# A change to a kernel

A Trainium2 kernel in raw Bass. Each change is traced through the code before it is run; then its result is given, and at the end why.

## The inputs

From the reference program:

~~~python
D_MODEL = 1024
BATCH = 1
SEQ = 256
DEPTH = 1
MEM_LEN = 256
HEAD_DIM = 64
MIX_WIDTH = D_MODEL
DA_WIDTH = MIX_WIDTH // 2
SB_WIDTH = MIX_WIDTH - DA_WIDTH
DA_HEADS = DA_WIDTH // (2 * HEAD_DIM)
DA_V = 2 * HEAD_DIM
SB_HEADS = SB_WIDTH // HEAD_DIM
DA_Q_COLS = DA_HEADS * 2 * HEAD_DIM
DA_K_COLS = DA_HEADS * 2 * HEAD_DIM
DA_V_COLS = DA_HEADS * DA_V
SB_COLS = SB_HEADS * HEAD_DIM
IN_COLS = DA_Q_COLS + DA_K_COLS + DA_V_COLS + 3 * SB_COLS
ROT_DIM = HEAD_DIM // 4
ROPE_THETA = 500000.0
X_HEADS = 4
X_HEAD_DIM = D_MODEL // X_HEADS
D_FF = 4 * D_MODEL
Q_BLOCK = 128
EPS = 1e-6
ROPE_THETA_2 = 10000.0
NORM_EPS = 1e-6
NEG = -1e30
NSA_HEADS = 12
NSA_KV_GROUPS = 3
NSA_HPG = NSA_HEADS // NSA_KV_GROUPS
CMP_BLOCK = 32
CMP_STRIDE = 16
CMP_HIDDEN = 256
SLC_BLOCK = 64
SLC_TOPK = 16
WIN_SIZE = 512
SLC_Q_BLOCK = 64
WIN_Q_BLOCK = 128
DIL_PAIRS = ((128, 1), (512, 4), (2048, 16))
DIL_GROUPS = len(DIL_PAIRS)
DIL_HPG = 4
DIL_HEADS = DIL_GROUPS * DIL_HPG
def setup_inputs(seed=0):
    out = dict(first_inputs(seed))
    for name, value in second_inputs(seed + 1).items():
        if name != "x":
            out[name + "_2"] = value
    return out
def setup_inputs(seed=0):
    import zlib
    import numpy as np
    out = dict(_drawn_inputs(seed))
    spreads = {}
    factors = {'lambda_k1': 3.127,
     'lambda_q2': 3.306,
     'g_subln': 4.834,
     'g_cross': 8.0,
     'g_mem': 8.0,
     'g_mlp': 3.211,
     'norm1_g_2': 7.557,
     'q_norm_a_2': 8.0,
     'k_norm_cmp_2': 8.0,
     'k_norm_slc_2': 8.0,
     'k_norm_win_2': 8.0,
     'cmp_k_pos_2': 5.913,
     'q_norm_b_2': 8.0,
     'k_norm_b_2': 8.0,
     'norm2_g_2': 8.825,
     'cmp_v_pos_2': 6.064}
    for name, (base, spread) in spreads.items():
        noise = np.random.default_rng([zlib.crc32(name.encode()), seed]).standard_normal(out[name].shape)
        drawn = base * np.exp(spread * noise) if base else spread * noise
        out[name] = __import__('jax').numpy.asarray(drawn.astype(out[name].dtype))
    for name, factor in factors.items():
        out[name] = (out[name] * factor).astype(out[name].dtype)
    return out
~~~

## The kernel

This version passes the check below. Parts that the changes do not touch are left out, as marked.

~~~python
import math
from contextlib import ExitStack
import numpy as np
import concourse.bass as bass
from concourse import mybir
D = 1024
S = 256
P = 128
NT = S // P
KT = D // P
HD = 64
EPS = 1e-6
# ... lines 13 to 58 left out
def build(nc, a, out):
# ... lines 60 to 62 left out
    with ctx:
# ... lines 64 to 72 left out
        xn = sb("xn", [P, NT, D])
        h = sb("h", [P, NT, D])
        gbuf = [sb(f"gain{i}", [P, D]) for i in range(2)]
# ... lines 76 to 87 left out
        def bank(b, n=1):
            return PS[:, 512 * b:512 * (b + n)]
# ... lines 90 to 126 left out
        sqb = xn[:, :, :].rearrange("p t c -> p (t c)")[:, 0:1536]
# ... lines 128 to 189 left out
        hg_ready, hg_var, h_scaled = sem("hg_ready"), sem("hg_var"), sem("h_scaled")
# ... lines 191 to 197 left out
        xn_ready = sem("xn_ready")
# ... lines 199 to 242 left out
        res_done = sem("res_done")
# ... lines 244 to 278 left out
        IN2 = len(strips)
# ... lines 280 to 304 left out
        W1_PARTS = [(kT.rearrange("p (k n) -> p k n", n=256), "cmp_k_w1_2", 8, 6),
# ... lines 306 to 309 left out
                    (xn[:, 1, 512:1024].rearrange("p (k n) -> p k n", n=256), "cmp_v_w1_2", 14, 2)]
# ... lines 311 to 450 left out
        def _(sp):
# ... lines 452 to 510 left out
            for b in range(4):
                t, c = b % 2, slice(512 * (b // 2), 512 * (b // 2) + 512)
                sp.wait_ge(res_done, b + 1)
                sp.dma_start(out[0, P * t:P * t + P, c], h[:, t, c]).then_inc(out_stored, 16)
            sp.wait_ge(out_stored, 64)
        @block.gpsimd
        def _(pool):
            cs2 = cst[:, C_CS2:C_CS2 + 64].rearrange("p (t f) -> p t f", t=NT)
            sn2 = cst[:, C_SN2:C_SN2 + 64].rearrange("p (t f) -> p t f", t=NT)
            nsn2 = cst[:, C_NSN2:C_NSN2 + 64].rearrange("p (t f) -> p t f", t=NT)
            def head_tables(i):
                G = nc.gpsimd
                T1, T2 = T12[i % 2]
                g = gq[:, 64 * i:64 * i + 64]
                t1 = T1.rearrange("p (t h f) -> p t h f", t=NT, h=2)
                t2 = T2.rearrange("p (t h f) -> p t h f", t=NT, h=2)
                if i >= 2:
                    pool.wait_ge(hn_done, i - 1)
                else:
                    pool.wait_ge(cst_loaded, 16)
                    pool.wait_ge(misc_loaded, 11 * 16)
                    pool.wait_ge(a_lo, 3)
                G.tensor_tensor(t1, cs2.unsqueeze(2).broadcast_to([P, NT, 2, 32]),
                                g.rearrange("p (h f) -> p h f", h=2).unsqueeze(1).broadcast_to([P, NT, 2, 32]), ALU.mult)
                G.tensor_tensor(t2[:, :, 0], nsn2, g[:, 32:64].unsqueeze(1).broadcast_to([P, NT, 32]), ALU.mult)
                G.tensor_tensor(t2[:, :, 1], sn2, g[:, 0:32].unsqueeze(1).broadcast_to([P, NT, 32]),
                                ALU.mult).then_inc(tables_ready, 1)
            for s in range(NS):
                if s in TABLES_AT:
                    for i in TABLES_AT[s]:
                        head_tables(i)
                if s == IN2 + 13:
                    pool.wait_ge(dl_weights, 1)
                    for t in range(NT):
                        o = u2[:, t, 512:1280].rearrange("p (s c) -> p s c", c=64)
                        G = nc.gpsimd
                        G.tensor_tensor(o, o, dl[1][:, 12 * t:12 * t + 12].unsqueeze(2).broadcast_to([P, 12, 64]),
                                        ALU.mult).then_inc(pool_step, 1)
                        pool.wait_ge(pool_step, 2 * t + 1)
                        G.tensor_tensor(u2[:, t, 512:768], u2[:, t, 512:768], u2[:, t, 768:1024],
                                        ALU.add).then_inc(pool_step, 1)
                        pool.wait_ge(pool_step, 2 * t + 2)
                        G.tensor_tensor(xn[:, t, 768:1024], u2[:, t, 512:768], u2[:, t, 1024:1280],
                                        ALU.add).then_inc(dl_mixed, 1)
                for q, n in enumerate(half_of[s]):
                    parts = pieces(s, q, halves[n][1])
                    if s == 0:
                        continue
                    if (s, q) in LO_SHARED:
                        parts = [(0, 1024)]
                    for i, (c0, c1) in enumerate(parts):
                        pool.wait_ge(hi_done, HI_COUNT[s, q, i])
                        size = 2048 if MLP1 + 2 <= s < IN2 or s >= MLP2 + 2 else 512
                        for d0 in range(c0, c1, size):
                            d1 = min(d0 + size, c1)
                            x = nc.gpsimd.tensor_tensor(LO[s % 2][:, 2048 * q + d0:2048 * q + d1], RAW[n % 3][:, d0:d1],
                                                        HI[s % 2][:, 2048 * q + d0:2048 * q + d1].bitcast(f32),
                                                        ALU.subtract)
                        if i == len(parts) - 1:
                            x.then_inc(lo_done, 1)
        @block.scalar
        def _(act):
            chain = [0]
            def link(ins):
# ... lines 575 to 586 stand in the diff
            strip_n = [0]
            def hi(s, part=None, piece=None):
                assert s == strip_n[0]
                strip_n[0] += part != 0
                for q, n in enumerate(half_of[s]):
                    if part is not None and q != part:
                        continue
                    if s >= 2:
                        weights_free(act, s - 2, q)
                    for i, (c0, c1) in enumerate(pieces(s, q, halves[n][1])):
                        if piece is not None and i != piece:
                            continue
                        if i == 0 and n == 2:
                            act.wait_ge(raw_part[2], 16)
                        else:
                            raw_wait(act, n)
                        nc.scalar.activation(HI[s % 2][:, 2048 * q + c0:2048 * q + c1], RAW[n % 3][:, c0:c1],
                                             ACT.Copy).then_inc(hi_done, 1)
            tb = [0]
            fill = [0]
            def fill_hi(b0=0, b1=4):
                buf, done = FILLS[fill[0]]
                act.wait_ge(strip_done, done)
                for b in range(b0, b1):
                    t, kh = b % 2, b // 2
                    act.wait_ge(tb_done, tb[0] + 1)
                    dst = XH[buf][:, 1024 * kh:1024 * kh + 1024].rearrange("p (k u) -> p k u", u=S)
                    src = bank(tb_at(tb[0])).rearrange("p (k u) -> p k u", u=P)
                    nc.scalar.activation(dst[:, :, P * t:P * t + P], src, ACT.Copy).then_inc(tb_hi, 1)
                    tb[0] += 1
                fill[0] += b1 == 4
            def fill_hi_between(s, stats=lambda: None):
                fill_hi(0, 2)
                hi(s, 0)
                fill_hi(2, 4)
                stats()
                hi(s, 1)
            def row_stats(i, src, ready):
                act.wait_ge(src_ready, ready)
                norm_stats(i, src)
            def exps(n):
                u = units[n]
                dn, nm = den_of(n)
                act.wait_ge(mx_done, n + 1)
                if n >= 2:
                    act.wait_ge(tr_done, n - 1)
                last = len(u["segs"]) - 1
                sc, per = scores_of(n), (last + 1) // 2
                for i in range(last + 1):
                    c = slice(u["w"] * i, u["w"] * i + u["w"])
                    dst = u["pr"][n % 2][:, c]
                    if u["kind"] == "diff" and i // per == 1:
                        dst = sc[:, 1, i % per, :]
                    x = nc.scalar.activation(dst, sc[:, i // per, i % per, :], ACT.Exp,
                                             bias=nm[:, i // per, i % per:i % per + 1],
                                             accum_out=dn[:, i // per, i % per:i % per + 1])
                    if i == last:
                        x.then_inc(ex_done, 1)
            act.wait_ge(rope_arg, 1)
            nc.scalar.activation(lame[:, 0:1], eps, ACT.Sin)
            def split(buf, src, k0):
                for k in range(k0, k0 + 4):
                    c = slice(S * k, S * k + S)
                    nc.scalar.activation(XH[buf][:, c], src[:, c], ACT.Copy,
                                         scale=gT[:, KT * buf + k:KT * buf + k + 1]).then_inc(split_hi, 1)
            act.wait_ge(gT_loaded, 16)
            act.wait_ge(xT_loaded[0], 16)
            split(0, xT, 0)
            def first_hi(n, i):
                if i == 0:
                    act.wait_ge(raw_part[n], 16)
                else:
                    raw_wait(act, n)
                nc.scalar.activation(HI[0][:, 2048 * n + 1024 * i:2048 * n + 1024 * i + 1024],
                                     RAW[n][:, 1024 * i:1024 * i + 1024], ACT.Copy).then_inc(hi_done, 1)
            first_hi(0, 1)
            act.wait_ge(xT_loaded[1], 16)
            split(0, xT, 4)
            first_hi(1, 0)
            first_hi(1, 1)
            strip_n[0] = 1
            hi(1, 0)
            act.wait_ge(rope_arg, 2)
# ... lines 670 to 678 stand in the diff
            split(1, memT, 4)
            hi(4, 0)
            act.wait_ge(mem_loaded, 16)
            norm_stats(1, memx)
            hi(4, 1)
            act.wait_ge(lam_arg, 1)
            nc.scalar.activation(lame, lams, ACT.Exp).then_inc(lam_exp, 1)
            tb[0] += 4
            hi(5)
            hi(6)
            hi(7)
            for n in range(U_X):
                exps(n)
                if n >= 4:
                    hi(8, n - 4)
            def sb_to_hi(half):
                act.wait_ge(z_pv, 2 * half + 2)
                nc.scalar.activation(sb_cols(XH, half), bank(2), ACT.Copy).then_inc(sb_hi, 1)
            def ya_to_hi(t):
                act.wait_ge(ya_done, t + 1)
                nc.scalar.activation(ya_cols(XH, t), ya_tile, ACT.Copy, scale=gsub).then_inc(ya_hi, 1)
            hi(9)
            for half in range(2):
                js = (2 * half, 2 * half + 1)
                if half == 1:
                    sb_to_hi(0)
                for j in js:
                    act.wait_ge(z_done, j + 1)
                    if j >= 2:
                        act.wait_ge(z_cum, j - 1)
                    link(nc.scalar.activation(wide(sbz[j % 2]), z_bank(j), ACT.Abs))
                if half == 1:
                    ya_to_hi(0)
                for j in js:
                    link(nc.scalar.activation(sbz[j % 2], sbz[j % 2], ACT.Exp, scale=-1.0))
                for j in js:
                    nc.scalar.activation(sbz[j % 2], sbz[j % 2], ACT.Ln, bias=1.0).then_inc(z_ln, 1)
                if half == 0:
                    act.wait_ge(sub_sq, 1)
                    link(nc.scalar.activation(y0_s, ss_s, ACT.Ln, scale=1.0 / P, bias=eps))
                if half == 0:
                    for j in js:
                        act.wait_ge(z_sp, j + 1)
                        nc.scalar.activation(XH[0][:, 768 * j:768 * j + 768], sbz[j], ACT.Copy).then_inc(z_hi, 1)
                    nc.scalar.activation(y0_s, y0_s, ACT.Exp, scale=-0.5).then_inc(sub_y0, 1)
                else:
                    ya_to_hi(1)
                for j in js:
                    act.wait_ge(z_cum, j + 1)
                    if j >= 2:
                        act.wait_ge(z_pv, j - 1)
                    nc.scalar.activation(wide(sba[j % 2]), z_bank(j), ACT.Exp).then_inc(z_at, 1)
                if half == 0:
                    hi(10)
                else:
                    sb_to_hi(1)
                    hi(11)
            hi(12)
            fill_hi_between(13, lambda: row_stats(2, h, 1))
            def cross_exps(n):
                act.wait_ge(mx_done, n + 1)
# ... lines 740 to 899 left out
        def _(dve):
# ... lines 901 to 904 left out
            def link(ins):
                chain[0] += 1
                ins.then_inc(dve_step, 1)
                dve.wait_ge(dve_step, chain[0])
# ... lines 909 to 913 left out
            def newton(r, ss, y0, width):
# ... lines 915 to 917 left out
                if n <= 3:
                    cols = [(m[:, i:i + 1], q[:, i:i + 1], r[:, i:i + 1], ss[:, i:i + 1], y0[:, i:i + 1])
                            for i in range(n)]
                    for mi, qi, ri, si, yi in cols:
                        V.tensor_scalar(mi, si, 1.0 / width, EPS, ALU.mult, ALU.add).then_inc(dve_step, 1)
                        V.tensor_scalar(qi, yi, yi, -0.5, ALU.mult, ALU.mult).then_inc(dve_step, 1)
                    chain[0] += 2 * n
                    for mi, qi, ri, si, yi in cols:
                        dve.wait_ge(dve_step, chain[0])
                        V.tensor_scalar(qi, qi, mi, 1.5, ALU.mult, ALU.add).then_inc(dve_step, 1)
# ... lines 928 to 932 left out
                    dve.wait_ge(dve_step, chain[0])
                    return
                V.tensor_scalar(m, ss, 1.0 / width, EPS, ALU.mult, ALU.add).then_inc(dve_step, 1)
                chain[0] += 1
                link(V.scalar_tensor_tensor(q, y0, -0.5, y0, ALU.mult, ALU.mult))
                link(V.tensor_tensor(q, q, m, ALU.mult))
                link(V.scalar_tensor_tensor(r, q, 1.5, y0, ALU.add, ALU.mult))
            def bc(ap, shape):
                return ap.broadcast_to(shape)
            tb = [0]
            fill = [0]
            def split_x(buf, src, k0=0, k1=KT):
                for k in range(k0, k1):
                    c = slice(S * k, S * k + S)
                    dve.wait_ge(split_hi, KT * buf + k + 1)
                    V.scalar_tensor_tensor(XL[buf][:, c], src[:, c], gT[:, KT * buf + k:KT * buf + k + 1],
                                           XH[buf][:, c].bitcast(f32), ALU.mult, ALU.subtract).then_inc(split_lo, 1)
            def fill_lo_block(b):
                buf, done = FILLS[fill[0]]
                dve.wait_ge(strip_done, done)
                t, kh = b % 2, b // 2
                dve.wait_ge(tb_hi, 4 * fill[0] + b + 1)
                c = slice(1024 * kh, 1024 * kh + 1024)
                dst = XL[buf][:, c].rearrange("p (k u) -> p k u", u=S)[:, :, P * t:P * t + P]
                sub = XH[buf][:, c].bitcast(f32).rearrange("p (k u) -> p k u", u=S)[:, :, P * t:P * t + P]
                src = bank(tb_at(tb[0])).rearrange("p (k u) -> p k u", u=P)
                V.tensor_tensor(dst, src, sub, ALU.subtract).then_inc(tb_evac, 1)
                tb[0] += 1
                fill[0] += b == 3
            def tb_take(fn, last=None):
                dve.wait_ge(tb_done, tb[0] + 1)
                fn(bank(tb_at(tb[0]))).then_inc(tb_evac, 1)
                tb[0] += 1
                dve.wait_ge(tb_evac, tb[0])
            def evac(s, dst, scale=None, rows=None, rb=False, rB=rB):
                d = strips[s]
                dve.wait_ge(strip_done, s + 1)
                src = bank(d["pair"], 2)
                if d["mode"] == "tok":
                    src = src.rearrange("p (t c) -> p t c", t=NT)[:, :, 0:d["w"]]
                if rows is not None:
                    V.tensor_tensor(dst, src, bc(rows.unsqueeze(2), [P, NT, d["w"]]), ALU.mult).then_inc(evac_done, 1)
                elif rb:
                    V.scalar_tensor_tensor(dst.rearrange("p (c u) -> p c u", u=S),
                                           src.rearrange("p (c u) -> p c u", u=S), scale,
                                           bc(rB.unsqueeze(1), [P, 4, S]), ALU.mult, ALU.mult).then_inc(evac_done, 1)
                elif scale is None:
                    V.tensor_copy(dst, src).then_inc(evac_done, 1)
                else:
                    V.tensor_scalar(dst, src, scale, None, ALU.mult).then_inc(evac_done, 1)
                dve.wait_ge(evac_done, d["evac"])
            def bank_wait(r, b):
                if b < 3:
                    dve.wait_ge(bank_done, 3 * r + b + 1)
                else:
                    dve.wait_ge(strip_done, BANKED[r] + 1)
            def scaled_copy(b):
                t, c = b % 2, slice(512 * (b // 2), 512 * (b // 2) + 512)
                V.tensor_tensor(hg[:, t, c], h[:, t, c], gbuf[0][:, c], ALU.mult).then_inc(hg_ready, 1)
            def residual(s, gain):
                r = BANKED.index(s)
# ... lines 994 to 1007 stand in the diff
                    signal(evac_done, 1)
                    signal(src_ready, 1)
                    fill_lo_block(3)
            def row_scale(i):
                dve.wait_ge(norm_sq, i + 1)
                newton(rstd_n[:, 2 * i:2 * i + 2], ss_n[:, 2 * i:2 * i + 2], y0_n[:, 2 * i:2 * i + 2], D)
            def rstd_diagonal(i):
                for t in range(NT):
                    x = V.tensor_scalar(diag[:, P * t:P * t + P], ident, rstd_n[:, 2 * i + t:2 * i + t + 1], None,
                                        ALU.mult)
                    x.then_inc(diag_ready, 1)
            def take_rstd(dst, rB=rB):
                bcasts[0] += 1
                dve.wait_ge(rb_done, bcasts[0])
                V.tensor_scalar(rB, dst[:, 0:S], -1.0, None, ALU.mult).then_inc(rb_taken, 1)
                dve.wait_ge(rb_taken, bcasts[0])
            def broadcast_rstd(i, dst, rB=rB):
                rstd_diagonal(i)
                take_rstd(dst, rB)
            V.memset(idle_in[:, :], 0.0).then_inc(idle_ready, 1)
            V.memset(eps, EPS).then_inc(rope_arg, 1)
            dve.wait_ge(rope_arg, 1)
            dve.wait_ge(gT_loaded, 16)
            link(V.tensor_copy(posf, posi))
            base = rp[:, 0:32].rearrange("p (s t f) -> p s t f", s=2, t=NT)
            for sc in range(2):
                link(V.tensor_tensor(base[:, sc], bc(posf.unsqueeze(2), [P, NT, 8]),
                                     bc(inv_f.unsqueeze(1), [P, NT, 8]), ALU.mult))
                link(V.tensor_scalar(rn[:, 16 * sc:16 * sc + 16], rp[:, 16 * sc:16 * sc + 16],
                                     1.0 / (2 * math.pi), 0.25 * sc, ALU.mult, ALU.add))
            link(V.tensor_scalar(rn, rn, BIG, -BIG, ALU.add, ALU.add))
            cur = rp[:, 0:32]
            for piece in TWO_PI:
                link(V.scalar_tensor_tensor(ang, rn, -piece, cur, ALU.mult, ALU.add))
                cur = ang
            link(V.tensor_scalar(ang[:, 16:32], ang[:, 16:32], math.pi / 2, None, ALU.add))
            V.tensor_scalar(ang, ang, PI_LOW, -PI_LOW, ALU.min, ALU.max).then_inc(rope_arg, 1)
            def lo_part(s, q, i):
                c0 = 2048 * q + 1024 * i
                n = 2 * s + q
                if (s, q, i) == (0, 0, 0):
                    dve.wait_ge(hi_first, 1)
                else:
                    dve.wait_ge(hi_done, HI_COUNT[s, q, min(i, len(pieces(s, q, 2)) - 1)])
                V.tensor_tensor(LO[s % 2][:, c0:c0 + 1024], RAW[n % 3][:, 1024 * i:1024 * i + 1024],
                                HI[s % 2][:, c0:c0 + 1024].bitcast(f32), ALU.subtract).then_inc(lo_first, 1)
            dve.wait_ge(raw_part[0], 16)
            V.tensor_copy(HI[0][:, 0:1024], RAW[0][:, 0:1024]).then_inc(hi_first, 1)
            dve.wait_ge(xT_loaded[0], 16)
            split_x(0, xT, 0, 4)
            signal(norm_used, 2)
            lo_part(0, 0, 0)
            lo_part(0, 0, 1)
            dve.wait_ge(xT_loaded[1], 16)
            split_x(0, xT, 4, 8)
            lo_part(0, 1, 0)
            lo_part(0, 1, 1)
            lo_part(1, 0, 1)
            row_scale(0)
            lo_part(2, 0, 1)
            evac(0, u_qa, rows=rstd_n[:, 0:2])
            evac(1, u_ka, rows=rstd_n[:, 0:2])
            lo_part(2, 1, 1)
            def rope1(u):
# ... lines 1072 to 1082 left out
                V.tensor_tensor(x2, tmp[2], tmp[3], ALU.add).then_inc(qk_ready, 1)
# ... lines 1084 to 1092 left out
            V.tensor_reduce(lams, lamp.rearrange("p (a c) -> p a c", a=2), AX.X, ALU.add).then_inc(lam_arg, 1)
# ... lines 1094 to 1096 left out
                for b in range(2):
                    tb_take(lambda src: V.tensor_scalar(dst[:, 512 * b:512 * b + 512], src, scale, None, ALU.mult))
            dve.wait_ge(msk_loaded, 16)
            V.tensor_copy(mbf[:, P:], msk).then_inc(masks_ready, 1)
            V.tensor_copy(identb, ident).then_inc(masks_ready, 1)
            dve.wait_ge(memT_loaded, 16)
            split_x(1, memT, 0, 4)
            evac(4, ksT, 1.0, rb=True)
            row_scale(1)
            split_x(1, memT, 4, 8)
            broadcast_rstd(1, bank(7), rBm)
            evac(5, u_vs, rows=rstd_n[:, 0:2])
            def unit_loop(n0, n1, post, hook, early=lambda i: None):
                for i in range(n0, n1 + 2):
                    if i < n1:
                        u = units[i]
                        dve.wait_ge(sc_done, i + 1)
                        V.tensor_reduce(den_of(i)[1], scores_of(i), AX.X, ALU.max, negate=True).then_inc(mx_done, 1)
                    if n0 <= i - 1 < n1:
                        u = units[i - 1]
                        if u["kind"] == "diff":
                            combine(i - 1, u)
                        early(i)
                        dve.wait_ge(tr_done, i)
                        if i - 1 >= 2:
                            dve.wait_ge(pv_done, i - 2)
                        c = slice(0, P * u["blocks"])
                        V.tensor_copy(u["pr"][2 + (i - 1) % 2][:, c], bank(6)[:, c]).then_inc(pt_done, 1)
                    if i - 2 >= n0:
                        dve.wait_ge(pv_done, i - 1)
                        post(i - 2, units[i - 2])
                    hook(i)
            def combine(n, u):
                dve.wait_ge(ex_done, n + 1)
                nh, w = len(u["hs"]), u["w"]
                dn = den_of(n)[0]
                p = u["pr"][n % 2]
                link(V.reciprocal(coef[:, 0:nh], dn[:, 1]))
                for s in range(nh):
                    V.tensor_scalar(coef[:, 2 + s:3 + s], coef[:, s:s + 1], nlam, dn[:, 0, s:s + 1],
                                    ALU.mult, ALU.mult).then_inc(dve_step, 1)
                chain[0] += nh
                dve.wait_ge(dve_step, chain[0])
                for s in range(nh):
                    p0, p1 = p[:, w * s:w * s + w], scores_of(n)[:, 1, s, :]
                    x = V.scalar_tensor_tensor(p0, p1, coef[:, 2 + s:3 + s], p0, ALU.mult, ALU.add)
                x.then_inc(diff_done, 1)
                dve.wait_ge(diff_done, n + 1)
            def post_diff(n, u):
                nh = len(u["hs"])
                dn = den_of(n)[0]
                link(V.reciprocal(dn[:, 1], dn[:, 0]))
                y = xn[:, u["t"], P * u["hs"][0]:P * u["hs"][0] + P * nh].rearrange("p (h d) -> p h d", d=P)
                V.tensor_tensor(y, bank(7)[:, 0:P * nh].rearrange("p (h d) -> p h d", d=P),
                                bc(dn[:, 1].unsqueeze(2), [P, nh, P]), ALU.mult).then_inc(ya_part, 1)
                dve.wait_ge(ya_part, n + 1)
                for s in range(nh):
                    c = 512 * u["t"] + P * (u["hs"][0] + s)
                    x = V.scalar_tensor_tensor(sq1[:, c:c + P], bank(7)[:, P * s:P * s + P], dn[:, 1, s:s + 1],
                                               y[:, s], ALU.mult, ALU.mult)
                x.then_inc(post_done, 1)
                dve.wait_ge(post_done, n + 1)
# ... lines 1159 to 1165 stand in the diff
                    evac(7, kmT[:, 1024:2048], 1.0, rb=True, rB=rBm)
            dve.wait_ge(misc_loaded, 11 * 16)
            link(V.tensor_scalar(gsub, gsub, 1.0 - LAM_INIT, None, ALU.mult))
            dve.wait_ge(lam_exp, 1)
            link(V.tensor_tensor(nlam, lame[:, 1:2], lame[:, 0:1], ALU.subtract))
            link(V.tensor_scalar(nlam, nlam, -LAM_INIT, None, ALU.add))
            unit_loop(0, U_X, post_diff, hook_diff, early_diff)
            ya = xn[:, :, 0:512]
            V.tensor_reduce(ss_s, sq1.rearrange("p (s c) -> p s c", c=P), AX.X, ALU.add).then_inc(sub_sq, 1)
            def sub_norm():
                dve.wait_ge(sub_y0, 1)
                newton(rs_s, ss_s, y0_s, P)
                yv = ya.rearrange("p t (h c) -> p t h c", c=P)
                rv = rs_s.rearrange("p (t h) -> p t h", t=NT)
                V.tensor_tensor(yv, yv, bc(rv.unsqueeze(3), [P, NT, 4, P]), ALU.mult).then_inc(ya_ready, 1)
            def ya_to_lo(t):
                dve.wait_ge(ya_hi, t + 1)
                V.scalar_tensor_tensor(ya_cols(XL, t), ya_tile, gsub, ya_cols(XH, t).bitcast(f32),
                                       ALU.mult, ALU.subtract).then_inc(ya_lo, 1)
            def sb_to_lo(half):
                dve.wait_ge(sb_hi, half + 1)
                V.tensor_tensor(sb_cols(XL, half), bank(2), sb_cols(XH, half).bitcast(f32),
                                ALU.subtract).then_inc(sb_lo, 1)
            for half in range(2):
                if half == 1:
                    sb_to_lo(0)
                    ya_to_lo(0)
                for j in (2 * half, 2 * half + 1):
                    dve.wait_ge(z_ln, j + 1)
                    V.scalar_tensor_tensor(wide(sbz[j % 2]), z_bank(j), 0.0, wide(sbz[j % 2]),
                                           ALU.max, ALU.add).then_inc(z_sp, 1)
                if half == 0:
                    for j in range(2):
                        dve.wait_ge(z_hi, j + 1)
                        c = slice(768 * j, 768 * j + 768)
                        V.tensor_tensor(XL[0][:, c], sbz[j], XH[0][:, c].bitcast(f32), ALU.subtract).then_inc(z_lo, 1)
                    sub_norm()
                else:
                    ya_to_lo(1)
                evac(8 + half, vm[:, :, 512 * half:512 * half + 512], rows=rstd_n[:, 2:4])
            sb_to_lo(1)
            residual(11, gbuf[0])
            signal(norm_used, 1)
            row_scale(2)
            broadcast_rstd(2, bank(7))
            evac(12, qxT[:, 0:1024], 0.0625, rb=True)
            def cross_max(n):
                dve.wait_ge(sc_done, n + 1)
                V.tensor_reduce(nmx[:, 4 * n:4 * n + 2], cross_scores(n), AX.X, ALU.max, negate=True).then_inc(mx_done, 1)
            def cross_den(n):
                dve.wait_ge(ex_done, n + 1)
                V.reciprocal(den[:, 4 * n:4 * n + 2], den[:, 4 * n:4 * n + 2]).then_inc(xden_done, 1)
            def cross_columns(n):
                dve.wait_ge(tr_done, n + 1)
                dve.wait_ge(pv_done, n - 1)
                V.tensor_copy(pr1[2 + n % 2], bank(6)).then_inc(pt_done, 1)
            def cross_lo(n):
                dve.wait_ge(xo_hi, n - U_X + 1)
                V.tensor_tensor(cross_out(XL, n), bank(7), cross_out(XH, n).bitcast(f32),
                                ALU.subtract).then_inc(post_done, 1)
            cross_max(U_X)
            cross_den(U_X)
# ... lines 1228 to 1291 left out
            for t in range(NT):
                V.tensor_scalar(m4[:, t:t + 1], ss_n[:, 8 + t:9 + t], 1.0 / D, EPS, ALU.mult, ALU.add).then_inc(dve_step, 1)
# ... lines 1294 to 1299 left out
            for t in range(NT):
                V.tensor_scalar(v5[:, t:t + 1], ss_n[:, 10 + t:11 + t], 1.0 / D, t_nr2[:, t:t + 1],
                                ALU.mult, ALU.add).then_inc(hg_var, 1)
# ... lines 1303 to 1309 left out
            for mi, qi, yi, ri in cols:
                V.tensor_scalar(qi, qi, mi, 1.5, ALU.mult, ALU.add).then_inc(dve_step, 1)
# ... lines 1312 to 1319 left out
            def head_norm(i, col, heads, outs):
# ... lines 1321 to 1329 left out
                V.tensor_reduce(ss_h[:, 0:2 * heads], sqb[:, 0:n].rearrange("p (s c) -> p s c", c=HD),
                                AX.X, ALU.add).then_inc(hn_ss, 1)
# ... lines 1332 to 1336 left out
                link(V.tensor_tensor(va, va, vb, ALU.add))
# ... lines 1338 to 1348 left out
            def key_norms():
# ... lines 1350 to 1363 left out
                V.tensor_reduce(ss_h[:, 0:12], vb.rearrange("p (s c) -> p s c", c=HD), AX.X, ALU.add).then_inc(hn_ss, 2)
# ... lines 1365 to 1372 left out
                link(V.tensor_tensor(va, va, vb.rearrange("p (a c) -> p a c", c=384), ALU.add))
# ... lines 1374 to 1418 left out
            V.tensor_tensor(hx4, src[:, :, 16:112].rearrange("p h (v m) -> p h v m", v=2),
                            bc(p4.unsqueeze(3), [P, 2, 2, 48]), ALU.add).then_inc(tb_evac, 1)
# ... lines 1421 to 1423 left out
            V.scalar_tensor_tensor(hu, hu, 1.0, hx, ALU.add, ALU.mult).then_inc(ge_arg, 1)
# ... lines 1425 to 1441 left out
            V.tensor_reduce(ss_h[0:15, 0:3], ksq.rearrange("p (g c) -> p g c", g=3), AX.X, ALU.add).then_inc(kc_ss, 1)
# ... lines 1443 to 1449 left out
            link(V.tensor_tensor(kva, kva, kvb, ALU.add))
# ... lines 1451 to 1472 left out
            tb_take(lambda src: V.tensor_tensor(
                s4, src[:, 0:384].rearrange("p (t m c) -> p t m c", t=NT, m=12)[:, :, :, 0:15],
                bc(cma.unsqueeze(2), [P, NT, 12, CMP_N]), ALU.add))
# ... lines 1476 to 1480 left out
            link(V.tensor_reduce(cden, s3, AX.X, ALU.add))
# ... lines 1482 to 1495 left out
            for b in range(3):
                t, c = divmod(512 * b, 768)
                if c + 512 <= 768:
                    tb_take(lambda src: V.tensor_copy(xn[:, t, c:c + 512], src))
                else:
                    dve.wait_ge(tb_done, tb[0] + 1)
                    src = bank(tb_at(tb[0]))
                    link(V.tensor_copy(xn[:, t, c:768], src[:, 0:768 - c]))
                    V.tensor_copy(xn[:, t + 1, 0:c + 512 - 768], src[:, 768 - c:512]).then_inc(tb_evac, 1)
# ... lines 1505 to 1508 left out
            def post_nsa(n, u):
# ... lines 1510 to 1515 left out
                y = xn[:, t, 64 * h0:64 * h0 + 128].rearrange("p (m c) -> p m c", c=64)
                if nb == 1:
# ... lines 1518 to 1522 left out
                    for m in range(2):
                        x = V.scalar_tensor_tensor(y[:, m], values_of(n)[:, 64 * m:64 * m + 64], coef[:, m:m + 1],
                                                   y[:, m], ALU.mult, ALU.add)
# ... lines 1526 to 1536 left out
                for b in range(nb):
                    link(V.tensor_tensor(y, y, wv[:, :, b], ALU.add))
# ... lines 1539 to 1562 left out
            def dilation_weights():
                dve.wait_ge(dl_exp, 1)
                link(V.tensor_reduce(d8v[1], lse.rearrange("p t g i -> p t i g"), AX.X, ALU.add))
# ... lines 1566 to 1568 left out
            def hook2(i):
# ... lines 1570 to 1576 left out
                if i == U_N + 16:
                    signal(xn_ready, 2)
                if i == NU:
                    dve.wait_ge(dl_mixed, 2)
                    signal(xn_ready, 1)
# ... lines 1582 to 1587 left out
            signal(xn_ready, 1)
# ... lines 1589 to 1591 left out
            for b in range(4):
# ... lines 1593 to 1598 left out
                V.tensor_tensor(xn[:, t, c], bank(b), gb, ALU.add).then_inc(xn_ready, 1)
# ... lines 1600 to 1609 left out
        def _(pe):
# ... lines 1611 to 1704 left out
            def fill_block(b):
                t, kh = b % 2, b // 2
                pe.wait_ge(xn_ready, 4 * fills[0] + b + 1)
                dst = tb_bank()
                for q in range(4):
                    c = P * (4 * kh + q)
                    last = T.transpose(dst[:, P * q:P * q + P], xn[:, t, c:c + P], ident)
# ... lines 1712 to 1901 left out
            for half in range(2):
# ... lines 1903 to 1908 left out
                else:
                    pe.wait_ge(ya_ready, 1)
                    for t in range(NT):
# ... lines 1912 to 1914 left out
                        for q in range(4):
                            last = T.transpose(ya_tile[:, q, :], xn[:, t, P * q:P * q + P], ident)
# ... lines 1917 to 2004 left out
            raw_wait(pe, RAW_W1)
            w1 = [[RAW[RAW_W1 % 3][:, 256 * k:256 * k + 256] for k in range(8)], []]
            for place, name, _, nk in W1_PARTS:
                w1[name == "cmp_v_w1_2"] += [place[:, k, :] for k in range(nk)]
            for k in range(16):
                for kv in range(2):
                    c = 144 * (k % 8) + 64 * kv + k // 8
                    last = T.matmul(dst[64 * kv:64 * kv + 64, 0:256], kcx[:, c:c + 64], w1[kv][k],
                                    start=k == 0, stop=k == 15)
                    if k == 7 and kv == 0:
                        last.then_inc(raw_used, 1)
            last.then_inc(tb_done, 1)
            strip(IN2 + 5, 0, 8)
            pe.wait_ge(kc_ready, 1)
            dst = tb_bank()
            for half in range(2):
                last = T.transpose(dst[:, P * half:P * half + P], hrow[:, P * half:P * half + P], ident)
            last.then_inc(tb_done, 1)
            strip(IN2 + 5, 8)
            pe.wait_ge(hid_ready, 1)
            dst = tb_bank()
            for kv in range(2):
                for g in range(3):
                    for i in range(1 if kv == 0 else 4):
                        o = dst[32 * i:32 * i + 15, 256 * kv + 64 * g:256 * kv + 64 * g + 64]
                        for half in range(2):
                            c = 96 * half + 48 * kv + 16 * g
                            last = T.matmul(o, hx[:, c:c + 15], w2sb[:, kv, half, :], start=half == 0, stop=half == 1)
            last.then_inc(tb_done, 1)
            pe.wait_ge(hn_done, 3)
            kd = [b.rearrange("p (t g c) -> p t g c", t=NT, g=3) for b in kdup]
            head_T(lambda pair, t: kd[pair // 3][:, t, pair % 3, :], 6)
            strip(IN2 + 6, 0, 10)
            pe.wait_ge(kc_ready, 2)
            dst = tb_bank()
            for g in range(3):
                last = T.transpose(dst[:, 16 * g:16 * g + 15], kcd[:, P * g:P * g + P], ident[0:15, 0:15])
            last.then_inc(tb_done, 1)
            strip(IN2 + 6, 10)
            pe.wait_ge(kc_ready, 3)
            dst = tb_bank()
            for t in range(NT):
                for pair in range(6):
                    c = 16 * (12 * t + 2 * pair)
                    last = T.matmul(dst[:, c:c + 32], qT[:, 256 * pair + P * t:256 * pair + P * t + P],
                                    kcB[:, 32 * (pair // 2):32 * (pair // 2) + 32], start=True, stop=True)
            last.then_inc(tb_done, 1)
            strip(IN2 + 7)
            strip(IN2 + 8)
            pe.wait_ge(hn_done, 4)
            head_T(lambda pair, t: u2[:, t, QB + P * pair:QB + P * pair + P], 6)
            pe.wait_ge(pc_ready, 1)
            for lo4, hi4 in ((0, 4), (4, 6)):
                dst = tb_bank()
                for q in range(lo4, hi4):
                    last = T.transpose(dst[:, P * (q - lo4):P * (q - lo4) + P], pc[:, P * q:P * q + P], ident)
                last.then_inc(tb_done, 1)
            strip(IN2 + 9)
            pe.wait_ge(pc_ready, 2)
            dsts = [tb_bank() for _ in range(3)]
            for b, dst in enumerate(dsts):
                for q in (2 * b, 2 * b + 1):
# ... lines 2067 to 2076 stand in the diff
                if k == 0:
                    pe.wait_ge(evac_act, 3)
                if k < 13:
                    strip(IN2 + 11, 16 * k // 13, 16 * (k + 1) // 13)
                    if k == 0:
                        pe.wait_ge(evac_act, 4)
                elif 13 <= k < 27:
                    strip(IN2 + 12, 16 * (k - 13) // 14, 16 * (k - 12) // 14)
                elif k == 27:
                    assert tb[0] == TB_Y2, tb[0]
                    fill_block(0)
                    fill_block(1)
            unit_loop(U_A, NU, hook2)
            strip(IN2 + 13, 0, 4, {0: tb[0] - 1, 2: tb[0]})
            fill_block(2)
            strip(IN2 + 13, 4, 8)
            pe.wait_ge(post_done, NU)
            fill_block(3)
            strip(IN2 + 13, 8)
            pe.wait_ge(tb_evac, tb[0])
            last_strip(IN2 + 14)
            strip(IN2 + 15, 0, 4, {0: tb[0] - 1, 2: tb[0]}, evac_wait=False)
            fill_block(2)
            strip(IN2 + 15, 4, 6)
            fill_block(3)
            strip(IN2 + 15, 6)
            pe.wait_ge(tb_evac, tb[0])
            last_strip(IN2 + 16)
            mlp_products(MLP2, NS)
def _pieces():
    rest, out = 2 * math.pi, []
    for bits in (8, 9, 9):
        e = math.floor(math.log2(rest))
        q = 2.0 ** (e - bits + 1)
        p = math.floor(rest / q) * q
        out.append(p)
        rest -= p
    return out + [float(np.float32(rest))]
TWO_PI = _pieces()
PI_LOW = float(np.nextafter(np.float32(math.pi), np.float32(0)))
TB_Y2 = 41
TB_W2 = 25
_INS = ["x", "mem", "g_mix", "w_in", "lambda_q1", "lambda_k1", "lambda_q2", "lambda_k2",
        "g_subln", "w_out", "g_cross", "g_mem", "w_xq", "w_xkv", "w_xo", "g_mlp", "w_up", "w_down",
        "g_final", "norm1_g_2", "w_in_2", "q_norm_a_2", "k_norm_cmp_2", "k_norm_slc_2", "k_norm_win_2",
        "cmp_k_pos_2", "cmp_k_w1_2", "cmp_k_w2_2", "cmp_v_pos_2", "cmp_v_w1_2", "cmp_v_w2_2",
        "q_norm_b_2", "k_norm_b_2", "w_o_a_2", "w_o_b_2", "w_out_2", "norm2_g_2", "w_up_2", "w_down_2"]
def kernel(**inputs):
    import numpy as _np
    import concourse.bacc as _bacc
    from concourse import mybir as _mybir
    from concourse.bass_utils import run_bass_kernel_spmd as _run
    nc = _bacc.Bacc("TRN2", target_bir_lowering=False, num_devices=1, dynamic_dma_scratch_size=1024)
    arrays, aps = {}, {}
    for name in _INS:
        v = _np.ascontiguousarray(inputs[name])
        arrays[f"in_{name}"] = v
        aps[name] = nc.dram_tensor(f"in_{name}", v.shape, _mybir.dt.from_np(v.dtype), kind="ExternalInput").ap()
    for name in ("x", "mem"):
        v = _np.asarray(inputs[name])[0].T.reshape(KT, P, S).transpose(1, 0, 2).reshape(P, KT * S)
        arrays[f"in_{name}T"] = _np.ascontiguousarray(v)
# ... lines 2138 to 2150 left out
~~~

## The check

Each version is built for the chip and then run in the instruction-level simulator with its race detector on. The run must end, and the outputs must be finite and agree with the reference within bounds. A version can fail by a data race, a semaphore race, a deadlock, NaN or inf, wrong values, a read of memory that it has not written, or a refusal by the build. The simulator fills memory that was never written with NaN and refuses most reads of bytes that still belong to an earlier tile.

## Change 1, to the kernel above

~~~diff
--- before.py
+++ after.py
@@ -575,12 +575,11 @@
                 chain[0] += 1
                 ins.then_inc(act_step, 1)
                 act.wait_ge(act_step, chain[0])
-            def norm_stats(i, src, between=lambda: None):
+            def norm_stats(i, src):
                 junk = AR[:, 4096:5120] if i == 0 else sq_junk
                 for t in range(NT):
                     link(nc.scalar.activation(xn[:, t, :] if i == 1 else junk, src[:, t, :], ACT.Square,
                                               accum_out=ss_n[:, 2 * i + t:2 * i + t + 1]))
-                between()
                 c = slice(2 * i, 2 * i + 2)
                 link(nc.scalar.activation(nr_n[:, c], ss_n[:, c], ACT.Ln, scale=1.0 / D, bias=eps))
                 nc.scalar.activation(y0_n[:, c], nr_n[:, c], ACT.Exp, scale=-0.5).then_inc(norm_sq, 1)
@@ -670,9 +669,8 @@
             nc.scalar.activation(scs, ang, ACT.Sin).then_inc(rope_sin, 1)
             hi(1, 1)
             act.wait_ge(x_loaded, 16)
-            norm_stats(0, h, lambda: hi(2, 0, 0))
-            hi(2, 0, 1)
-            hi(2, 1)
+            norm_stats(0, h)
+            hi(2)
             hi(3)
             act.wait_ge(memT_loaded, 16)
             split(1, memT, 0)
@@ -994,14 +992,14 @@
                 for b in range(4):
                     t, c = b % 2, slice(512 * (b // 2), 512 * (b // 2) + 512)
                     bank_wait(r, b)
-                    x = V.tensor_tensor(h[:, t, c], h[:, t, c], bank(b), ALU.add)
                     if gain is None:
-                        x.then_inc(res_done, 1)
+                        V.tensor_tensor(h[:, t, c], h[:, t, c], bank(b), ALU.add).then_inc(res_done, 1)
                         continue
-                    link(x)
+                    link(V.tensor_tensor(bank(b), h[:, t, c], bank(b), ALU.add))
                     if b == 0 and s in GAIN_OF:
                         dve.wait_ge(gain_loaded[GAIN_OF[s]], 16)
-                    V.tensor_tensor(xn[:, t, c], h[:, t, c], gain[:, c], ALU.mult).then_inc(xn_ready, 1)
+                    V.tensor_tensor(xn[:, t, c], bank(b), gain[:, c], ALU.mult).then_inc(xn_ready, 1)
+                    V.tensor_copy(h[:, t, c], bank(b))
                     if b >= 1:
                         fill_lo_block(b - 1)
                 if gain is not None:
@@ -1159,7 +1157,6 @@
             def early_diff(i):
                 if i == 2:
                     V.tensor_copy(tri2, cst[:, C_TRI:C_TRI + 256]).then_inc(tri_ready, 1)
-                if i == 3:
                     evac(6, kmT[:, 0:1024], 1.0, rb=True, rB=rBm)
             def hook_diff(i):
                 if i == 7:
@@ -2067,10 +2064,10 @@
                     last = T.matmul(dst[:, 256 * (q % 2):256 * (q % 2) + 256], pcT[q // 4][:, P * (q % 4):P * (q % 4) + P],
                                     vcB[:, 256 * (q % 3):256 * (q % 3) + 256], start=True, stop=True)
                 last.then_inc(tb_done, 1)
-            strip(IN2 + 10, 0, 8)
+            strip(IN2 + 10, 0, 10)
             pe.wait_ge(hn_done, 5)
             head_T(lambda pair, t: u2[:, t, KB + P * pair:KB + P * pair + P], 6)
-            strip(IN2 + 10, 8)
+            strip(IN2 + 10, 10)
             pe.wait_ge(tb_evac, tb[0])
             def hook2(i):
                 k = i - U_A
~~~

### Trace

1. Hunks in order.
 - `norm_stats` loses `between`. It touches `AR`/`xn` scratch, `ss_n`, `nr_n`, `y0_n` and `norm_sq`.
 - ACT now runs `norm_stats(0, h)`, then `hi(2)`. This touches `HI[0]`, RAW slots, `hi_done` and `strip_n`.
 - `residual` with a gain writes the sum into PSUM `bank(b)`, multiplies it into `xn`, then copies it to `h`. It touches banks 0 to 3, `xn_ready`, `evac_done` and `src_ready`.
 - `evac(6, ...)` moves from `i == 3` to `i == 2` of `early_diff`.
 - The PE cut of strip `IN2 + 10` moves from 8 to 10 around `wait_ge(hn_done, 5)`.

2. Does `hi(2)` keep the counts? Before, `hi(2,0,0)` and `hi(2,0,1)` added 0 to `strip_n`, and `hi(2,1)` added 1. Now `part=None` gives `None != 0`, so it adds 1 once. `assert s == strip_n[0]` sees 2, then `hi(3)` sees 3. The pieces are issued as (q0,0), (q0,1), (q1,...), in the same order, each with one `hi_done`. Every `HI_COUNT` value keeps its meaning.

3. Can moving Ln and Exp ahead of `hi(2,0,0)` hang? The Ln waits only for the Squares through `link`, and the final Exp only for the Ln through `link`. `norm_sq` therefore rises earlier. The delayed (q0,0) piece waits on `weights_free(act, 0, 0)` and the RAW load, as it did. DVE reaches `row_scale(0)` before `lo_part(2,0,1)`, and ACT now produces them in that order too. No cycle appears. The printed callers, `norm_stats(0, h)`, `norm_stats(1, memx)` and `row_stats`, pass two arguments, so the narrower signature fits them.

4. Is `V.tensor_tensor(bank(b), h[:, t, c], bank(b), ALU.add)` legal? The output is 512 fp32, exactly one bank, with 4-byte elements. One input is SBUF and one is PSUM, within the limit of one PSUM tensor input that the Trainium skill gives under PSUM. Output and input 1 are the same addresses in the same order, and a PSUM operand excludes the two-port modes. The written bits stay untouched. They would matter only to a later accumulation without a fresh start; the deciding strip code is left out, but these banks held finished products before as well.

5. First trip of the residual, b=0: t=0, c=0:512. `bank_wait` precedes the add. `link` makes DVE wait for its completion, so the `xn` multiply reads the new PSUM value. The copy then writes `h[:, 0, 0:512]`; the add that read those bytes has completed. The gain wait for b=0 still stands before the multiply. Values: previously `h` received the fp32 sum and `xn` was `h*gain`; now both derive from the same fp32 sum in PSUM. No rounding is added.

6. Middle trip, b=1: add to bank 1, link, multiply, copy, then `fill_lo_block(0)`. `xn_ready` now rises before the copy reads the bank. Can PE overwrite `bank(b)` on that increment? `fill_block(b)` writes `tb_bank()`, whose numbering is left out. The wait map on strip `IN2 + 15`, `{0: tb[0] - 1, 2: tb[0]}, evac_wait=False`, has the strip's steps wait until each of the last two transpose blocks is evacuated. The transpose banks are likely separate from banks 0 to 3. That is an inference, not a printed bank number.

7. Last trip, b=3: the copy of `h[:, 1, 512:1024]` has no increment. Next come `fill_lo_block(2)`, then `signal(evac_done, 1)` and `signal(src_ready, 1)`. Formerly `link(x)` guaranteed the `h` write was complete by then. ACT's `row_stats(2, h, 1)` waits `src_ready` and squares `h`. The `xn_ready` chain does not cover this copy, because it follows the multiply.
 So the order depends on what `signal` is. On a trailing engine instruction of the strict FIFO DVE queue, the increment comes behind the copy. On a sequencer-only instruction it would not be a completion signal, by the Trainium skill's PSUM page, and this would be a race. The definition of `signal` is left out.
 The printed DVE code does let one attached increment stand for earlier instructions: in `combine`, only the last `x.then_inc(diff_done, 1)` marks all products. The `xden` and `post_done` style is the same.

8. The copies for b=0, 1 and 2 lie ahead of the following linked add, whose completion is awaited, so only b=3 depends on step 7. For the PE side of bank 3, `fill_lo_block(2)` and `fill_lo_block(3)` carry `tb_evac` increments behind the copy, and PE does `pe.wait_ge(tb_evac, tb[0])` in the printed second-block sequences. A later DVE reader of `h` comes after many awaited operations. The single open reader is ACT's Square on `src_ready`.

9. Does `evac(6)` at i=2 deadlock? DVE has then issued `mx_done` for units 0, 1 and 2, and `pt_done` for unit 0. It waits `strip_done >= 7` before giving `pt_done` for unit 1. A hang needs PE to place the end of strip 6 behind work that waits for what DVE gives only after this `evac`, such as the value product of unit 1. ACT issues `hi(6)` and `hi(7)` before any `exps`, so the weights do not wait on the units. PE's unit schedule is left out, so this stays a risk with no printed line for or against. Evacuation order (5, 6, 7) and its numbering hold.

10. Strip `IN2 + 10`, pieces 8 and 9, now run before `head_T`. They may need half q=1 of the weights. A hang would need ACT to fill that half only after work behind this `head_T`; that ACT code is left out. The same 0-to-10 cut appears at `strip(IN2 + 6, 0, 10)`, so the index is in range. The two ranges 0..10 and 10..16 cover every piece once.

11. Weighing: arithmetic, counts and operand rules hold. The first candidate fault is a data race on `h[:, 1, 512:1024]` if `signal` is sequencer-only. The second is a hang at `evac(6)`. Neither is shown by the printed lines. The riskiest new access is the uncounted copy to `h` at b=3, closed by `signal(src_ready, 1)` if that increment rides an in-order DVE instruction. The forecast is a pass, with real doubt on that point.

Verdict before the run: it passes the check (chance of passing: 60 in 100).

### Result

The version failed with a data race.

~~~text
RaceCondition: Single-core race (core 0)
READ(h) without proper synchronization with prior op WRITE(h) which is DVE instruction #284, but this READ is only synchronized with DVE instructions through #283.
Prior Instruction I-2568 : DVE TensorCopy out=[dt.float32@h_set+1536:[[2048, 128], [1, 512]]] in=[dt.float32@ps_set+1536:[[4096, 128], [1, 512]]] 
Current Instruction I-2580 : DVE TensorTensor out=[dt.float32@arena_set+5796:[[16712, 128], [1, 512]]] in=[dt.float32@h_set+1536:[[2048, 128], [1, 512]], dt.float32@gain0_set+512:[[1024, 128], [1, 512]]] op=AluOpType.mult  update:S[hg_ready]++1
~~~

## Trying a fix

The message names two DVE instructions. Write #284 is the `TensorCopy` from `ps_set+1536` to `h_set+1536`: 1536 is 1024 + 512, so t=1, c=512:1024, the b=3 trip of `residual`. The reader is `scaled_copy(3)`, whose multiply by `gbuf[0]` increments `hg_ready`; DVE is synchronized only through #283. Before the change, `link(x)` awaited the add that wrote `h`. Now `link` awaits the write to `bank(b)`, and the new `V.tensor_copy(h[:, t, c], bank(b))` has neither increment nor wait. Copies 0 to 2 are followed by the next trip's linked add; copy 3 is not. A same-engine read after a write needs completion. The repair must await the copy; linking it at the write covers every later reader, where a wait in `scaled_copy` would cover one.

~~~diff
--- before.py
+++ after.py
@@ -1000,5 +1000,5 @@
                         dve.wait_ge(gain_loaded[GAIN_OF[s]], 16)
                     V.tensor_tensor(xn[:, t, c], bank(b), gain[:, c], ALU.mult).then_inc(xn_ready, 1)
-                    V.tensor_copy(h[:, t, c], bank(b))
+                    link(V.tensor_copy(h[:, t, c], bank(b)))
                     if b >= 1:
                         fill_lo_block(b - 1)
~~~

Each copy now increments `dve_step`, and DVE waits for it before `fill_lo_block`, `signal(src_ready, 1)` or `scaled_copy`. `link` raises `chain[0]` by the same one, so later counts agree, and `xn_ready` still precedes the copy, so PE is not held in a cycle. Left are the moved cut of strip `IN2 + 10`, which may lie behind this fault, and a reuse of banks 0 to 3 released by `xn_ready`. Both rest on left-out lines; a pass is likelier. Chance of passing: 84 in 100.

The patched version passed the check.

The run confirms that awaiting the copy closes the reported race, in the simulator only, with no run on a chip. The patch cures the fault but orders more than needed: the trips for `b` 0 to 2 were already covered, as the cause says, and `link` now holds DVE before each `fill_lo_block(b - 1)` too. The earlier `evac(6, ...)` and the strip cut passed along with it, neither tested alone.

## Why change 1 failed

The deciding rule comes from the message: queue order on DVE does not order a read after a write. The Trainium skill's VectorE page agrees that the DRAIN does not, but reports one intervening DVE op as removing the stale read. `fill_lo_block(2)` and `fill_lo_block(3)` stand between in the queue, so a chip likely reads this pair correctly: a measurement, not a guarantee. Before the change, `link(x)` protected every block of `h`.

The trace in hindsight. Step 8 went wrong: "A later DVE reader of `h` comes after many awaited operations. The single open reader is ACT's Square". No DVE reader was named and no wait was counted. Listing the printed readers of `h`, `scaled_copy` among them, and asking each for the wait that covers the b=3 copy would have raised the question. The call of `scaled_copy(3)` is left out, so the printed lines alone could not settle it.

Step 7 reached the right instruction and noted that `link(x)` was lost, but tied the outcome to `signal` and to ACT alone. It also cited `xden` as one increment standing for several instructions; `cross_den` attaches it to a single one, so it is no example. Step 11 repeats the fault of step 7: it counts the copy as closed by `signal(src_ready, 1)`, a count on which no printed DVE line waits. The possible hang of step 9, `evac(6, ...)` at `i == 2`, is also in the patched version, as is the cut in step 10; neither stopped that run.

To carry over. When a change moves a buffer's write to a new last instruction with no awaited increment, list every later reader, those on the same engine included, and find for each the wait that covers that write, in every loop trip and above all in the last.
